# A change to a kernel

A Trainium2 kernel in raw Bass. Each change is traced through the code before it is run; then its result is given, and at the end why.

## The inputs

From the reference program:

~~~python
D_MODEL = 1024
BATCH = 1
SEQ = 256
DEPTH = 2
CHUNK = 64
Q_BLOCK = 128
PLE_DIM = 256
D_FF = 2816
CONV_DIM = 512
CONV_GROUPS = 8
CONV_K = 3
N_HEADS = 8
NOPE_DIM = 128
ROPE_DIM = 64
V_DIM = 128
Q_LORA = 384
KV_LORA = 256
ROPE_THETA = 10000.0
EPS = 1e-6
QK_DIM = NOPE_DIM + ROPE_DIM
ATTN_SCALE = QK_DIM ** -0.5
IN_SPLITS = (CONV_DIM, CONV_DIM, CONV_DIM, Q_LORA, KV_LORA, ROPE_DIM, D_MODEL, D_MODEL)
IN_COLS = sum(IN_SPLITS)
GLA_HEADS = 4
GLA_DK = D_MODEL // 2 // GLA_HEADS
GLA_DV = D_MODEL // GLA_HEADS
GLA_GATE_RANK = 16
GLA_TAU = 16.0
GLA_CHUNK = 64
NSA_HEADS = 16
NSA_GROUPS = 4
NSA_HPG = NSA_HEADS // NSA_GROUPS
NSA_HEAD_DIM = D_MODEL // NSA_HEADS
CMP_BLOCK = 32
CMP_STRIDE = 16
CMP_HIDDEN = 256
SLC_BLOCK = 64
SLC_TOP_N = 16
WINDOW = 512
ROPE_THETA_2 = 500000.0
ROT_DIM = NSA_HEAD_DIM // 4
N_EXPERTS = 16
N_EXPERT_GROUPS = 4
EXPERTS_PER_GROUP = N_EXPERTS // N_EXPERT_GROUPS
TOP_K = 2
D_FF_EXPERT = D_MODEL // 4
DN_ALPHA = (2 * DEPTH) ** 0.25
def setup_inputs(seed=0):
    out = dict(first_inputs(seed))
    for name, value in second_inputs(seed + 1).items():
        if name != "x":
            out[name + "_2"] = value
    return out
def setup_inputs(seed=0):
    import zlib
    import numpy as np
    out = dict(_drawn_inputs(seed))
    spreads = {}
    factors = {'nsa_cmp_pe_2': 2.721}
    for name, (base, spread) in spreads.items():
        noise = np.random.default_rng([zlib.crc32(name.encode()), seed]).standard_normal(out[name].shape)
        drawn = base * np.exp(spread * noise) if base else spread * noise
        out[name] = __import__('jax').numpy.asarray(drawn.astype(out[name].dtype))
    for name, factor in factors.items():
        out[name] = (out[name] * factor).astype(out[name].dtype)
    return out
~~~

## The kernel

This version passes the check below. Parts that the changes do not touch are left out, as marked.

~~~python
import math
from contextlib import ExitStack, contextmanager
import numpy as np
import concourse.bass as bass
from concourse import mybir
F32 = mybir.dt.float32
F32R = mybir.dt.float32r
BF16 = mybir.dt.bfloat16
I32 = mybir.dt.int32
ALU = mybir.AluOpType
ACT = mybir.ActivationFunctionType
AX = mybir.AxisListType
P = 128
T = 256
TT = T // P
D = 1024
KD = D // P
DEPTH = 2
DFF = 2816
CONV = 512
QL, KVL, ROPE, NOPE, VD, NH = 384, 256, 64, 128, 128, 8
QKD = NOPE + ROPE
SCALE = QKD ** -0.5
CHUNK = 64
EPS, LN_EPS = 1e-6, 1e-5
GH, GDK, GDV, GRANK, GTAU = 4, 128, 256, 16, 16.0
NHEADS, NG, HPG, DH = 16, 4, 4, 64
# ... lines 28 to 31 left out
NE, EG = 16, 4
# ... lines 33 to 56 left out
MASK_COLS = 2 * 3 * P
LAYER_SMALL = dict(ffn1=8, mix=8, qn=3, kvn=2, conv=12, ffn2=8, ple=8)
# ... lines 59 to 78 left out
LAYER_AT, _ = offsets(LAYER_SMALL)
# ... lines 80 to 117 left out
    seen = end[None, None, :] <= pos[:, :, None]
# ... lines 119 to 147 left out
def weight_stream(a):
# ... lines 149 to 180 left out
    q, k, v, _, r = np.split(w, np.cumsum([nk, nk, nv, GRANK]), axis=1)
# ... lines 182 to 185 left out
    q, kc, vc, ks, vs, kw, vw, _ = np.split(w, np.cumsum([NHEADS * DH] + [n] * 6), axis=1)
# ... lines 187 to 228 left out
class Seen:
    def __init__(self, who, per_trip):
        self.who, self.per_trip, self.count, self.loops = who, per_trip, {}, []
    def more(self, sem, n=1, tag=""):
        key = sem.name + tag
        self.count[key] = self.count.get(key, 0) + n
        return self.at(sem, tag)
    def at(self, sem, tag=""):
# ... lines 237 to 244 left out
    def loop(self, engine, label, trips):
        before = dict(self.count)
# ... lines 247 to 254 left out
def two_blocks(nc, per_trip, stream, consts, masks, smalls, x_in, p_in, pos_in, out):
    n_units = stream.shape[0]
    with ExitStack() as ctx:
        def sb(name, shape, dt=F32):
            return ctx.enter_context(nc.sbuf_tensor(name, shape, dt))
        def sem(name):
            return ctx.enter_context(nc.semaphore(name))
# ... lines 262 to 276 left out
        mask_bf = sb("mask_bf", [P, MASK_COLS], BF16)
        ident_bf = sb("ident_bf", [P, P], BF16)
        zero = sb("zero", [P, 512], BF16)
        stats = sb("stats", [P, 64])
# ... lines 281 to 283 left out
        y_hi = nc.alloc_sbuf_tensor_at("y_hi", [P, KD, T], F32R, offset=y_at)
        y_lo = nc.alloc_sbuf_tensor_at("y_lo", [P, KD, T], F32R, offset=y_at + 4 * KD * T)
        raw_y = nc.alloc_sbuf_tensor_at("raw_y", [P, 2, UNIT], F32, offset=y_at)
        slots_x = nc.alloc_sbuf_tensor_at("slots_x", [P, BLOCKS, 2, KD, P], F32R, offset=arena_at)
        psa = ctx.enter_context(nc.psum_tensor("psa", [P, 4, 512], F32))
        psd = ctx.enter_context(nc.psum_tensor("psd", [P, 4, 512], F32))
# ... lines 290 to 295 left out
        def view(at, *shape):
            n = math.prod(shape)
            v = arena[:, at:at + n]
            if len(shape) == 1:
                return v
            names = "abcd"[:len(shape)]
            return v.rearrange(f"p ({' '.join(names)}) -> p {' '.join(names)}",
                               **{c: s for c, s in zip(names, shape)})
# ... lines 304 to 312 left out
        ident, ones = const("ident"), const("ones")
# ... lines 314 to 336 left out
        probs1 = view(14860, 3, 384)
# ... lines 338 to 342 left out
        probs_t1 = [t[:].rearrange("p a t -> p (a t)")[:, 0:384] for t in (side, act_gate)]
# ... lines 344 to 382 left out
        parts_bn = stats[:, 0:48].rearrange("p (a j s) -> p a j s", a=TT, s=6)
        tok_mv = stats[:, 48:52].rearrange("p (a s) -> p a s", s=2)
        tok_rstd, tok_shift = stats[:, 52:54], stats[:, 54:56]
        rms_by_token = stats[:, 56:58]
        turn_psd = [psd_of(b) for b in range(4)]
        turn_rest = [psd_of(0), psd_of(1), psa_of(1), psa_of(3)]
        nsa_q = view(0, KD, T)
# ... lines 390 to 396 stand in the diff
        nsa_vc = view(14336, 2, 2, P)
        nsa_hid_rows = view(11264, 2, CHID)
        nsa_s = view(12288, TT, NHEADS, 16)
        nsa_p = view(12800, TT, NHEADS, 16)
        nsa_pt = view(11264, NG, T)
        nsa_probs = view(12288, 3, 384)
        nsa_probs_t = [view(13440 + 384 * i, 384) for i in range(2)]
        nsa_hid = view(15360, 4, 60)
        nsa_kcm = view(15600, 64)
        nsa_kct = view(15664, 64)
# ... lines 407 to 412 stand in the diff
        pool_ready = sem("pool_ready")
        raw_full = [sem(f"raw_full{s}") for s in range(SLOTS + 3)]
        raw_rest = [sem(f"raw_rest{s}") for s in range(SLOTS)]
        hi_done = sem("hi_done")
# ... lines 417 to 433 left out
        xh_ready = sem("xh_ready")
        x_ready = sem("x_ready")
        s_done = sem("s_done")
        nmax_ready = sem("nmax_ready")
        exp_done = sem("exp_done")
        p_ready = sem("p_ready")
        t_done = sem("t_done")
        pt_ready = sem("pt_ready")
        pv_done = sem("pv_done")
        o_done = sem("o_done")
# ... lines 444 to 446 left out
        pt_copied = sem("pt_copied")
        for_act = sem("for_act")
        for_pe = sem("for_pe")
        act_out = sem("act_out")
        pe_out = sem("pe_out")
        pe_to_act = sem("pe_to_act")
# ... lines 453 to 458 stand in the diff
        tok_rstd_ready = sem("tok_rstd_ready")
        shift_ready = sem("shift_ready")
        first_normal, second_normal = sem("first_normal"), sem("second_normal")
# ... lines 462 to 476 left out
        def pair(bank):
            return psa[:, bank, :].rearrange("p (a t) -> p a t", a=2)
# ... lines 479 to 487 left out
        def _(sp):
# ... lines 489 to 541 left out
        def _(pool):
# ... lines 543 to 551 left out
            pool.tensor_copy(ident_bf[:], ident).then_inc(pool_ready, 1)
# ... lines 553 to 555 left out
            for kind in range(2):
                pool.wait_ge(keys_copied, kind + 1)
                pool.tensor_tensor(x32[:, 2 * kind:2 * kind + 2, :], nsa_k32[:, kind],
                                   const("cosk").unsqueeze(1).broadcast_to([P, 2, T]),
                                   ALU.mult).then_inc(keys_by_cos, 1)
# ... lines 561 to 566 stand in the diff
            seen.more(unit_done, SLOTS, "result")
            ring = [0]
            def step(ins):
                ins.then_inc(act_step, 1)
                act.wait_ge(act_step, seen.more(act_step))
            moe_ring = []
            def split_hi():
                s = ring[0] % SLOTS
                ring[0] += 1
                if moe_ring:
# ... lines 577 to 579 left out
                    act.activation(w_hi[:, s, :], raws[r], ACT.Copy).then_inc(hi_done, 2)
# ... lines 581 to 583 left out
                act.activation(w_hi[:, s, UNIT_HALVES[0]], raw[:, s, UNIT_HALVES[0]], ACT.Copy).then_inc(hi_done, 1)
                act.wait_ge(raw_rest[s], seen.more(raw_rest[s], 16))
                act.activation(w_hi[:, s, UNIT_HALVES[1]], raw[:, s, UNIT_HALVES[1]], ACT.Copy).then_inc(hi_done, 1)
            def split_x(pieces, src, hi, to=0):
                for a, b in pieces:
                    act.wait_ge(x32_ready, seen.more(x32_ready))
                    act.activation(hi[:, to + a:to + b, :], src[:, a:b, :], ACT.Copy).then_inc(xh_ready, 1)
            def operand_piece(j, gains, hi):
# ... lines 592 to 594 left out
                ins.then_inc(xh_ready, 1)
# ... lines 596 to 609 left out
            def inverse_root(mean_square, features=D, eps=EPS):
# ... lines 611 to 613 left out
                act.activation(rstd[:], rstd[:], ACT.Exp, scale=-0.5).then_inc(rstd_ready, 1)
            def token_norm(i, z, banks, split=False):
# ... lines 616 to 618 left out
                act.activation(tok_rstd, tok_rstd, ACT.Exp, scale=-0.5).then_inc(tok_rstd_ready, 1)
                act.wait_ge(shift_ready, seen.more(shift_ready))
                for tt in range(TT):
                    ins = act.activation(normal(tt, 1), z(tt, 1), ACT.Identity, scale=tok_rstd[:, tt:tt + 1],
                                         bias=tok_shift[:, tt:tt + 1])
                ins.then_inc(second_normal, 1)
                def scale_and_shift(pair_of):
                    act.wait_ge(turned, seen.more(turned, 2))
                    for k in (2 * pair_of, 2 * pair_of + 1):
                        c = i * KD + k
                        ins = act.activation(h[:, k, :], banks[pair_of][:, (k % 2) * T:(k % 2) * T + T], ACT.Identity,
                                             scale=small("ln_g")[:, c:c + 1], bias=small("ln_b")[:, c:c + 1])
# ... lines 631 to 634 left out
                def high(j):
                    lo, hi = PIECES[j]
                    act.activation(x_hi[:, lo:hi, :], h[:, lo:hi, :], ACT.Copy).then_inc(xh_ready, 1)
# ... lines 638 to 653 left out
            def feed_forward(label, trips, hid_to=y_hi):
                def trip(first):
# ... lines 656 to 668 left out
                    act.activation(hid_to[:, 0:2, :], side[:], ACT.Copy).then_inc(hid_hi, 1)
# ... lines 670 to 674 left out
            def moe(last):
                def tokens_hi(half):
                    for tt in range(TT):
                        act.wait_ge(token_out, seen.more(token_out))
                        act.activation(token_h[:, tt, 512 * half:512 * half + 512], psa[:, 2 * half + tt, :],
                                       ACT.Copy).then_inc(token_hi, 1)
                def slots(k, part):
                    act.wait_ge(gathered, seen.more(gathered))
                    bs = gather_blocks[part]
                    act.activation(slots_x[:, bs, 0, k, :],
                                   gather_banks[(2 * k + part) % 6][:, 0:P * (bs.stop - bs.start)].rearrange(
                                       "p (b s) -> p b s", s=P), ACT.Copy).then_inc(slots_hi, 1)
# ... lines 687 to 690 left out
                def hidden_hi(n):
                    act.wait_ge(moe_turned, seen.more(moe_turned))
                    act.activation(hid_h[:, n % 2], psa[:, 2 + n % 2, 0:SIDE].rearrange("p (k s) -> p k s", k=2),
                                   ACT.Copy).then_inc(moe_hid_hi, 1)
                def out_hi(b):
                    for half in range(2):
# ... lines 697 to 700 left out
                        act.activation(y_h[:, b, 512 * half:512 * half + 512], psd[:, 2 * (b % 2) + half, :],
                                       ACT.Copy).then_inc(moe_out_hi, 1)
# ... lines 703 to 705 left out
                act.activation(logits_t[0:NE, :], psd[0:NE, 0, 0:T], ACT.Copy).then_inc(logits_copied, 1)
# ... lines 707 to 714 left out
                for n in range(TILES):
# ... lines 716 to 719 left out
                    if n == 0:
                        act.wait_ge(one_hot_turned, seen.more(one_hot_turned))
                        act.activation(one_hot_t[:, 0:2, :], psd[:, 2, :].rearrange("p (b t) -> p b t", b=2), ACT.Copy)
                        act.activation(one_hot_t[:, 2:4, :], psa[:, 2, :].rearrange("p (b t) -> p b t", b=2), ACT.Copy)
                        act.activation(one_hot_t[:, 4, :], psa[:, 3, 0:T], ACT.Copy).then_inc(one_hot_copied, 1)
                    if n >= EG and n % EG == 0:
                        out_hi(n // EG - 1)
                    if more or not last:
                        split_hi()
                    hidden_hi(n)
# ... lines 730 to 736 stand in the diff
                        act.wait_ge(nmax_ready, seen.more(nmax_ready))
                        b = 8 * (t % 4)
                        act.activation(probs[:, t % 3, 0:P], psa[:, t % 4, 0:P], ACT.Exp,
                                       bias=stats[:, b + 2:b + 3], scale=scale, accum_out=stats[:, b + 4:b + 5])
                        act.activation(probs[:, t % 3, P:384], psa[:, t % 4, P:384], ACT.Exp,
                                       bias=stats[:, b + 3:b + 4], scale=scale,
                                       accum_out=stats[:, b + 5:b + 6]).then_inc(exp_done, 1)
# ... lines 744 to 751 stand in the diff
            split_hi()
            split_hi()
            squares()
            with seen.loop(act, "layers", DEPTH) as l:
# ... lines 756 to 766 left out
                act.activation(cos1, trig_x[:, 1, :], ACT.Sin).then_inc(act_out, 1)
# ... lines 768 to 772 left out
                act.activation(rstd_low[:], rstd_low[:], ACT.Exp, scale=-0.5).then_inc(rstd_ready, 1)
                units(4)
                split_x([(0, 3)], q_c, y_hi, to=4)
                split_x([(0, 2)], kv_c, y_hi)
                units(4)
                act.wait_ge(for_act, seen.more(for_act))
                act.activation(g_conv, g_conv, ACT.Sigmoid).then_inc(act_out, 1)
                units(4)
                split_x([(0, 4)], conv_c, x_hi)
# ... lines 782 to 788 stand in the diff
                act.activation(x_hi[:, 6:8, :], p_all[:, bass.ds(l * 2, 2), :], ACT.Copy).then_inc(act_out, 1)
                feed_forward("ffn2", FF_TRIPS, x_hi)
                operand(gain("ple"), y_hi)
                units(2, lambda j: act.activation(g_mla[:, 4 * j:4 * j + 4, :], four(j), ACT.Copy).then_inc(gate_out, 1))
# ... lines 793 to 814 left out
            act.activation(gla_t, gla_t, ACT.Ln, bias=1.0).then_inc(act_out, 1)
# ... lines 816 to 819 left out
            act.activation(gla_kend, gla_t, ACT.Exp, scale=1.0 / GTAU).then_inc(act_out, 1)
# ... lines 821 to 825 left out
            for i in range(GH):
                act.wait_ge(pe_to_act, seen.more(pe_to_act))
                act.activation(sq8[:, 2 * i:2 * i + 2, :], pair(i), ACT.Square).then_inc(head_squared, 1)
            logs_and_powers()
            act.wait_ge(stat_done, seen.more(stat_done))
            step(act.activation(gla_rs, psd[:, 0:2, :].rearrange("p a (b t) -> p (a b) t", b=2), ACT.Ln,
                                bias=LN_EPS, scale=1.0 / GDV))
            act.activation(gla_rs, gla_rs, ACT.Exp, scale=-0.5).then_inc(rstd_ready, 1)
# ... lines 834 to 841 left out
            for a in range(2):
# ... lines 843 to 847 left out
                act.activation(by_block(y_hi, a)[:, :, 60:62], pe_both, ACT.Copy).then_inc(xh_ready, 1)
            units(2)
            act.wait_ge(pe_to_act, seen.more(pe_to_act))
            act.activation(nsa_gates, psa[:, 2, 0:96].rearrange("p (a c) -> p a c", a=2),
                           ACT.Sigmoid).then_inc(act_out, 1)
            units(2 + 2 + 1)
            act.wait_ge(for_act, seen.more(for_act))
            act.activation(nsa_hid, nsa_hid, ACT.Silu).then_inc(act_out, 1)
# ... lines 856 to 872 stand in the diff
            moe(last=True)
            token_norm(3, scattered, turn_rest)
        @block.vector
        def _(dve):
# ... lines 877 to 879 left out
            def step(ins):
                ins.then_inc(dve_step, 1)
                dve.wait_ge(dve_step, seen.more(dve_step))
            def mark(signal):
                dve.drain().then_inc(signal, 1)
            def settle():
                dve.drain()
            moe_ring = []
            def split_lo():
                s = ring[0] % SLOTS
                ring[0] += 1
                if moe_ring:
                    r = moe_ring.pop(0)
                    dve.wait_ge(hi_done, seen.more(hi_done, 2))
                    dve.tensor_tensor(w_lo[:, s, :], raws[r], w_hi[:, s, :], ALU.subtract).then_inc(lo_done, 2)
                    return
                for c in UNIT_HALVES:
                    dve.wait_ge(hi_done, seen.more(hi_done))
                    dve.tensor_tensor(w_lo[:, s, c], raw[:, s, c], w_hi[:, s, c], ALU.subtract).then_inc(lo_done, 1)
            def split_x(pieces, src, hi, lo, to=0):
                for a, b in pieces:
                    dve.wait_ge(xh_ready, seen.more(xh_ready))
                    dve.tensor_tensor(lo[:, to + a:to + b, :], src[:, a:b, :], hi[:, to + a:to + b, :],
                                      ALU.subtract).then_inc(x_ready, 1)
            def operand_lo(j, gains, to):
                dve.wait_ge(xh_ready, seen.more(xh_ready))
# ... lines 906 to 909 left out
                ins.then_inc(x_ready, 1)
            def fold_squares():
                dve.wait_ge(sq_ready, seen.more(sq_ready))
                step(dve.tensor_tensor(x32[:, 0:4, :], x32[:, 0:4, :], x32[:, 4:8, :], ALU.add))
                dve.tensor_tensor(x32[:, 0:2, :], x32[:, 0:2, :], x32[:, 2:4, :], ALU.add).then_inc(folded, 1)
# ... lines 915 to 959 left out
            def feed_forward(label, trips, hid=(y_hi, y_lo), after=None):
                def trip(first):
# ... lines 962 to 966 left out
                    times_rstd(act_gate[:], pair(0)).then_inc(gate_scaled, 1)
# ... lines 968 to 976 left out
                    dve.tensor_tensor(hid[1][:, 0:2, :], side[:], hid[0][:, 0:2, :],
                                      ALU.subtract).then_inc(hid_ready, 1)
# ... lines 979 to 983 left out
                for b in range(4):
# ... lines 985 to 990 left out
                    dve.scalar_tensor_tensor(hb, db, 0.5, hb, ALU.mult, ALU.add).then_inc(norm_in, 1)
                    if b > 0:
                        operand_lo(b - 1, *after)
# ... lines 994 to 1003 stand in the diff
                    if t < items:
                        b, s = 8 * (t % 4), t % 4
                        dve.wait_ge(s_done, seen.more(s_done))
                        dve.tensor_reduce(stats[:, b:b + 1], psa[:, s, 0:P], AX.X, ALU.max)
                        step(dve.tensor_reduce(stats[:, b + 1:b + 2], psa[:, s, P:384], AX.X, ALU.max))
                        dve.tensor_scalar(stats[:, b + 2:b + 4], stats[:, b:b + 2], -scale, None,
                                          ALU.mult).then_inc(nmax_ready, 1)
                    if 0 <= t - 1 < items:
                        u = t - 1
# ... lines 1013 to 1020 stand in the diff
                                          ALU.mult).then_inc(p_ready, 1)
            dve.memset(zero[:], 0.0).then_inc(for_pe, 1)
            dve.sem_inc(lo_done, 2 * SLOTS)
# ... lines 1024 to 1026 left out
            settle()
# ... lines 1028 to 1032 left out
            with seen.loop(dve, "layers", DEPTH) as l:
# ... lines 1034 to 1039 left out
                def low(j):
# ... lines 1041 to 1102 left out
                dve.wait_ge(act_out, seen.more(act_out, 2))
# ... lines 1104 to 1294 left out
            def moe(last):
# ... lines 1296 to 1304 left out
                def slots(k, part):
                    bs = gather_blocks[part]
                    dve.wait_ge(slots_hi, seen.more(slots_hi))
                    dve.tensor_tensor(slots_x[:, bs, 1, k, :],
                                      gather_banks[(2 * k + part) % 6][:, 0:P * (bs.stop - bs.start)].rearrange(
                                          "p (b s) -> p b s", s=P),
                                      slots_x[:, bs, 0, k, :].bitcast(F32), ALU.subtract).then_inc(slots_lo, 1)
# ... lines 1312 to 1316 left out
                def hidden_lo(n):
                    dve.wait_ge(moe_hid_hi, seen.more(moe_hid_hi))
                    dve.tensor_tensor(hid_l[:, n % 2], psa[:, 2 + n % 2, 0:SIDE].rearrange("p (k s) -> p k s", k=2),
                                      hid_h[:, n % 2].bitcast(F32), ALU.subtract).then_inc(moe_hid_lo, 1)
                def out_lo(b):
                    for half in range(2):
                        c = slice(512 * half, 512 * half + 512)
                        dve.wait_ge(moe_out_hi, seen.more(moe_out_hi))
                        dve.tensor_tensor(y_l[:, b, c], psd[:, 2 * (b % 2) + half, :], y_h[:, b, c].bitcast(F32),
                                          ALU.subtract).then_inc(moe_out_lo, 1)
# ... lines 1327 to 1329 left out
                bias = small("b_router").unsqueeze(1).broadcast_to([P, TT, NE])
# ... lines 1331 to 1359 left out
                dve.tensor_tensor(r_tmp.rearrange(by_token, a=TT), r_sel.rearrange(by_token, a=TT),
                                  r_den.unsqueeze(2).broadcast_to([P, TT, NE]), ALU.mult).then_inc(gates_ready, 1)
# ... lines 1362 to 1386 left out
            def shifted(kind):
                dst = nsa_c32[:, kind].rearrange("p (q s) t -> p q s t", s=2)
                src = pair(kind)
                low, high = slice(0, DH), slice(DH, P)
                dve.tensor_copy(dst[low, :, 0, :], src[low])
                dve.tensor_copy(dst[high, :, 0, 0:T - 1], src[low, :, 1:T])
                dve.tensor_copy(dst[low, :, 1, :], src[high])
                return dve.tensor_copy(dst[high, :, 1, 0:T - 1], src[high, :, 1:T])
            def rope(dst, n, c, s, products):
                tmp = x32[:, 0:n, :]
                dve.wait_ge(pe_out, seen.more(pe_out))
                dve.tensor_tensor(tmp, dst, c.unsqueeze(1).broadcast_to([P, n, T]), ALU.mult)
                settle()
# ... lines 1400 to 1406 stand in the diff
                    lo, hi = (by_block(part, a)[:, i0:i0 + 8, 0:60].rearrange("p i (c g) -> p i c g", g=NG)
                              for part in (y_lo, y_hi))
                    dve.tensor_tensor(lo, block_tokens(a, i0), hi, ALU.subtract)
                dve.tensor_tensor(by_block(y_lo, a)[:, :, 60:62], pe_both, by_block(y_hi, a)[:, :, 60:62],
                                  ALU.subtract).then_inc(x_ready, 1)
            for kind in range(2):
                units(1, lambda _: shifted(kind))
# ... lines 1414 to 1424 left out
            dve.memset(nsa_ks, 0.0)
            units(1, None)
            tmp = rope(nsa_q, KD, const("cosk"), const("sink"), psd[:].rearrange("p a (b t) -> p (a b) t", b=2))
            step(dve.tensor_tensor(nsa_q, nsa_q, tmp, ALU.add))
            mark(for_pe)
            def hidden_rows(kind, bank):
                return lambda _: dve.tensor_copy(nsa_hid_rows[0:CROWS, kind, :], psa[0:CROWS, bank, 0:CHID])
# ... lines 1432 to 1438 stand in the diff
            g_c = nsa_gates.rearrange("p a (h r) -> p a h r", r=3)
            top, total, share, seen_gate = (nsa_st[:, i, :] for i in range(4))
            dve.tensor_tensor(seen_gate.rearrange(by_head, a=TT), g_c[:, :, :, 0],
                              const("any_key").unsqueeze(2).broadcast_to([P, TT, NHEADS]), ALU.mult)
            units(1, hidden_rows(1, 0))
            units(1, lambda _: dve.tensor_copy(nsa_k32[:, 0], pair(1)))
# ... lines 1445 to 1448 left out
            dve.tensor_tensor(nsa_hid, hid[:, :, 0:60], stats[:, 32:36].unsqueeze(2).broadcast_to([P, 4, 60]),
                              ALU.add).then_inc(for_act, 1)
            dve.wait_ge(act_out, seen.more(act_out))
# ... lines 1452 to 1474 left out
            def rope_keys(kind, dst, products):
                keys, tmp = nsa_k32[:, kind], x32[:, 2 * kind:2 * kind + 2, :]
# ... lines 1477 to 1489 left out
            dve.tensor_tensor(rows_s, rows_s, top.unsqueeze(2).broadcast_to([P, nrow, 16]),
                              ALU.subtract).then_inc(for_act, 1)
            rope_keys(0, nsa_ks, pair(3))
            dve.wait_ge(act_out, seen.more(act_out))
            step(dve.tensor_reduce(total, rows_p, AX.X, ALU.add))
            step(dve.reciprocal(share, total))
            step(dve.tensor_tensor(share, share, seen_gate, ALU.mult))
            dve.tensor_tensor(nsa_rows.rearrange("p a h c -> p (a h) c")[:, :, 0:16], rows_p,
                              share.unsqueeze(2).broadcast_to([P, nrow, 16]), ALU.mult).then_inc(for_pe, 1)
            rope_keys(1, nsa_kw, pair(2))
            mark(for_pe)
# ... lines 1501 to 1510 stand in the diff
            split_lo()
            moe(last=True)
            token_norm(3, scattered, turn_rest, 2)
        @block.tensor
        def _(pe):
# ... lines 1516 to 1524 left out
            def settle(leave=0):
                while len(pending) > leave:
                    signal = pending.pop(0)
                    pe.wait_ge(signal, seen.more(signal))
            def product(out, w, x, first, last, weights_move=False):
                (wh, wl), (xh, xl) = w, x
                for n, (a, b) in enumerate(((wh, xh), (wh, xl), (wl, xh))):
                    lhs, rhs = (b, a) if weights_move else (a, b)
                    ins = pe.matmul(out, lhs, rhs, start=first and n == 0, stop=last and n == 2,
                                    skip_group_check=True)
                return ins
            def parts(s, a, b):
                return w_hi[:, s, a:b], w_lo[:, s, a:b]
            def columns(outs, nk, x, k0=0, first_wait=()):
                s = take()
                n = len(outs)
                for j, out in enumerate(outs):
                    for k in range(nk):
                        if j == 0 and k in first_wait:
                            pe.wait_ge(x_ready, seen.more(x_ready))
# ... lines 1545 to 1551 left out
            def dense(n, nk, blocks, operand, signal=evac, first_wait=(), k0=0, bank=0,
                      acc=psa):
                banks = max(1, blocks // 2)
                for j in range(n):
                    settle(4 // banks - 1)
                    b0 = 2 * ((bank + j * banks) % 4)
                    columns([block_of(b0 + i, acc) for i in range(blocks)], nk, operand, k0,
                            first_wait if j == 0 else ())
                    if signal is not None:
                        pending.append(signal)
            def stat(out, src, n=KD, signal=stat_done, wait=None, every=KD):
                for k in range(n):
                    if wait is not None and k % every == 0:
# ... lines 1565 to 1568 left out
            def keep_warm(n, bank):
                for _ in range(n):
                    pe.matmul(bank, zero[:, 0:P], zero[:], start=True, stop=True, skip_group_check=True)
            def residual(out, tt, ks, first=False):
                for n, k in enumerate(ks):
                    pe.matmul(out[:, n * P:n * P + P], h[:, k, tt * P:tt * P + P], const("alpha_ident"),
                              start=first and n == 0, stop=False, skip_group_check=True)
# ... lines 1576 to 1589 stand in the diff
            def token_norm(banks):
                keep_warm(12, banks[3])
                for half, ready in enumerate((first_normal, second_normal)):
                    pe.wait_ge(ready, seen.more(ready))
# ... lines 1594 to 1599 left out
            def feed_forward(label, trips, operand=x, hid=y):
                def gate_up(bank, waits=()):
                    columns([block_of(2 * bank), block_of(2 * bank + 1)], KD, operand, 0, waits)
# ... lines 1603 to 1630 left out
            def moe():
# ... lines 1632 to 1639 left out
                for j, piece in enumerate(PIECES):
                    ready = (even_normed, odd_normed)[j % 2]
                    pe.wait_ge(ready, seen.more(ready))
# ... lines 1643 to 1660 left out
                pe.matmul(psa[:, 1, n:n + EG], ones, r_win[:, EG:n], start=False, stop=True,
                          skip_group_check=True).then_inc(ranked, 1)
# ... lines 1663 to 1704 left out
                def scatter(piece, blocks):
                    half, tt = piece // 2, piece % 2
                    for b in blocks:
                        for y_part in (y_h, y_l):
                            ins = pe.matmul(scatter_banks[piece], one_hot_t[:, b, tt * P:tt * P + P],
                                            y_part[:, b, 512 * half:512 * half + 512],
                                            start=b == 0 and y_part is y_h, stop=b == EG and y_part is y_l,
                                            skip_group_check=True)
# ... lines 1713 to 1717 left out
                for b in range(BLOCKS):
                    for tt in range(TT):
                        ins = pe.matmul(psd[:, 3, b * NE:b * NE + NE], one_hot_f[:, tt, b * P:b * P + P],
                                        r_tmp[:, tt * NE:tt * NE + NE], start=b == 0 and tt == 0, stop=tt == 1,
                                        skip_group_check=True)
# ... lines 1723 to 1741 left out
                down(TILES - 1)
                for piece in range(4):
                    residual(scatter_banks[piece], piece % 2, range(4 * (piece // 2), 4 * (piece // 2) + 4))
                for piece in range(4):
# ... lines 1746 to 1756 stand in the diff
                        for n, (a, b) in enumerate(terms):
                            ins = pe.matmul(out[:, P * tt:P * tt + keys], a, b, start=False,
                                            stop=tt == 1 and n == len(terms) - 1, skip_group_check=True)
                    ins.then_inc(s_done, 1)
                def turn(t):
                    pe.wait_ge(p_ready, seen.more(p_ready))
                    for i in range(3):
                        ins = pe.transpose(psd[:, t % 2, P * i:P * i + P], probs[:, t % 3, P * i:P * i + P], ident)
# ... lines 1765 to 1786 stand in the diff
                    if t == 2:
                        settle()
                    if 0 <= t - 2 < items:
# ... lines 1790 to 1797 stand in the diff
            seen.more(norm_in, 4)
            seen.more(sq_ready)
            with seen.loop(pe, "layers", DEPTH):
                feed_forward("ffn1", FF_TRIPS)
                for j, n in enumerate((2, 1, 2, 2)):
                    dense(1, KD, n, x, first_wait=STARTS if j == 0 else (), bank=j)
# ... lines 1804 to 1810 left out
                pe.wait_ge(x_ready, seen.more(x_ready, 2))
# ... lines 1812 to 1830 left out
                dense(2, 4, 4, x, first_wait=(0,), acc=psd)
# ... lines 1832 to 1842 left out
                dense(4, KD, 2, x, signal=None, first_wait=STARTS)
# ... lines 1844 to 1848 left out
                for j in range(4):
                    if j == 2:
                        settle()
                    dense(1, KD, 2, y, signal=None, first_wait=STARTS if j == 0 else (), bank=j)
# ... lines 1853 to 1857 left out
            dense(1, KD, 2, x, first_wait=STARTS)
# ... lines 1859 to 1917 left out
            for i in range(GH):
                for dv in range(2):
                    v0 = i * GDV + dv * P
                    for tt in range(TT):
                        pe.matmul(psa[:, i, dv * T + tt * P:dv * T + tt * P + P], gla_v[:, tt, v0:v0 + P],
                                  gla_scores[:, 2 * i + tt, :], start=dv == 0 and tt == 0, stop=False,
                                  skip_group_check=True)
# ... lines 1925 to 1936 left out
            for bank in range(4):
                pe.wait_ge(heads_read, bank + 1)
# ... lines 1939 to 1949 left out
            dense(2 + 4, KD, 2, x, first_wait=STARTS)
# ... lines 1951 to 1966 left out
            pe.wait_ge(x_ready, seen.more(x_ready))
# ... lines 1968 to 1973 left out
            pe.wait_ge(x_ready, seen.more(x_ready))
# ... lines 1975 to 2021 left out
            for gr in range(NG):
                for tt in range(TT):
                    ins = pe.transpose(psd[:, 2 + gr // 2, (gr % 2) * T + tt * P:(gr % 2) * T + tt * P + P],
                                       nsa_rows[:, tt, 4 * gr:4 * gr + 4, :].rearrange("p a c -> p (a c)"), ident)
# ... lines 2026 to 2044 stand in the diff
def kernel(**inputs):
    import concourse.bacc as bacc
    from concourse.bass_utils import run_bass_kernel_spmd
    a = {name: np.asarray(v) for name, v in inputs.items()}
# ... lines 2049 to 2072 left out
~~~

## The check

Each version is built for the chip and then run in the instruction-level simulator with its race detector on. The run must end, and the outputs must be finite and agree with the reference within bounds. A version can fail by a data race, a semaphore race, a deadlock, NaN or inf, wrong values, a read of memory that it has not written, or a refusal by the build. The simulator fills memory that was never written with NaN and refuses most reads of bytes that still belong to an earlier tile.

## Change 1, to the kernel above

~~~diff
--- before.py
+++ after.py
@@ -390,7 +390,9 @@
         nsa_ks = view(2048, 2, 2, T)
         nsa_kw = view(3072, 2, 2, T)
         nsa_rows = view(4096, TT, NHEADS, 32)
-        nsa_v = view(6144, 2, TT, NG, 192)
+        nsa_v = view(6144, 2, TT, NG, DH)
+        nsa_parts = view(7168, 2, 2 * T)
+        nsa_sum = view(8192, 2, T)
         nsa_k32 = view(9216, 2, 2, T)
         nsa_c32 = view(11264, 2, NG, T)
         nsa_hidr = view(13312, 2, NG, P)
@@ -407,6 +409,8 @@
         nsa_kc = view(15728, 2, 2, 16)
         nsa_gates = view(15984, TT, 48)
         nsa_st = view(16080, 4, 32)
+        nsa_top = view(16208, 4, 2)
+        nsa_den, nsa_share = view(16216, 2, 8), view(16232, 2, 8)
         stream_in = sem("stream_in")
         inputs_in = sem("inputs_in")
         consts_in = sem("consts_in")
@@ -453,6 +457,7 @@
         dve_step = sem("dve_step")
         act_step = sem("act_step")
         heads_read = sem("heads_read")
+        parts_ready, summed, o_summed = sem("parts_ready"), sem("summed"), sem("o_summed")
         h_scaled, r_scaled = sem("h_scaled"), sem("r_scaled")
         z_done = sem("z_done")
         moments_known = sem("moments_known")
@@ -561,6 +566,11 @@
             pool.wait_ge(arena_free, 2)
             pool.iota(slot_ids, [[1, BLOCKS * P]], base=0, channel_multiplier=0,
                       allow_small_or_imprecise_dtypes=True).then_inc(ids_ready, 1)
+            for i in range(KD):
+                pool.wait_ge(parts_ready, i + 1)
+                parts = nsa_parts[:, i % 2].rearrange("p (x b d) -> p x b d", b=2, d=DH)
+                pool.tensor_tensor(nsa_sum[:, i % 2].rearrange("p (x d) -> p x d", d=DH), parts[:, :, 0, :],
+                                   parts[:, :, 1, :], ALU.add).then_inc(summed, 1)
         @block.scalar
         def _(act):
             seen = Seen("act", per_trip)
@@ -730,7 +740,7 @@
                     if more:
                         split_hi()
                 out_hi(BLOCKS - 1)
-            def attention(items, scale, probs, probs_t, per_out):
+            def attention(items, scale, probs, probs_t):
                 act.preload_act_table(ACT.Exp)
                 for t in range(items + 4):
                     if t < items:
@@ -744,8 +754,8 @@
                     if 0 <= t - 2 < items:
                         act.wait_ge(t_done, seen.more(t_done))
                         act.activation(probs_t[t % 2], psd[:, t % 2, 0:384], ACT.Copy).then_inc(pt_ready, 1)
-                    if 0 <= t - 4 and (t - 4) % per_out == per_out - 1:
-                        i = (t - 4) // per_out
+                    if 0 <= t - 4:
+                        i = t - 4
                         act.wait_ge(pv_done, seen.more(pv_done))
                         act.activation(y_hi[:, i, :], psd[:, 2 + i % 2, 0:T], ACT.Copy).then_inc(xh_ready, 1)
             operand(gain_in, x_hi)
@@ -782,7 +792,7 @@
                 act.wait_ge(for_act, seen.more(for_act))
                 act.activation(g_mla, g_mla, ACT.Sigmoid).then_inc(act_out, 1)
                 units(3 + 1 + 1 + 2)
-                attention(NH, SCALE, probs1, probs_t1, 1)
+                attention(NH, SCALE, probs1, probs_t1)
                 pieces_behind(lambda j: split_x([PIECES[j]], merged, x_hi))
                 pieces_behind(lambda j: operand_piece(j, gain("ffn2"), y_hi))
                 squares()
@@ -856,17 +866,34 @@
             units(1)
             act.preload_act_table(ACT.Exp)
             act.wait_ge(for_act, seen.more(for_act))
-            act.activation(nsa_p, nsa_s, ACT.Exp, scale=DH ** -0.5).then_inc(act_out, 1)
+            act.activation(nsa_p, nsa_s, ACT.Exp).then_inc(act_out, 1)
             units(1)
             split_hi()
             act.wait_ge(unit_done, seen.more(unit_done, tag="result"))
             for tt in range(TT):
-                ins = act.activation(nsa_v[:, :, tt, :, DH:2 * DH],
+                ins = act.activation(nsa_v[:, :, tt],
                                      psa[:, tt, :].rearrange("p (b g d) -> p b g d", b=2, g=NG), ACT.Copy)
             ins.then_inc(evac, 1)
             act.wait_ge(pe_to_act, seen.more(pe_to_act))
             act.activation(nsa_pt, four(1, psd), ACT.Copy).then_inc(pt_copied, 1)
-            attention(2 * NHEADS, DH ** -0.5, nsa_probs, nsa_probs_t, 4)
+            items = 2 * NHEADS
+            for t in range(items + 7):
+                if t < items:
+                    i, branch, side_of = t // 4, t % 4 // 2, t % 2
+                    c = 2 * side_of + branch
+                    act.wait_ge(nmax_ready, seen.more(nmax_ready))
+                    act.activation(nsa_probs[:, t % 3, 0:P], psa[:, t % 3, 0:P], ACT.Exp,
+                                   bias=nsa_top[:, t % 4, 0:1], accum_out=nsa_den[:, i % 2, c:c + 1])
+                    act.activation(nsa_probs[:, t % 3, P:384], psa[:, t % 3, P:384], ACT.Exp,
+                                   bias=nsa_top[:, t % 4, 1:2],
+                                   accum_out=nsa_den[:, i % 2, 4 + c:5 + c]).then_inc(exp_done, 1)
+                if 0 <= t - 2 < items:
+                    act.wait_ge(t_done, seen.more(t_done))
+                    act.activation(nsa_probs_t[t % 2], psd[:, t % 2, 0:384], ACT.Copy).then_inc(pt_ready, 1)
+                if t >= 10 and (t - 10) % 4 == 0:
+                    i = (t - 10) // 4
+                    act.wait_ge(o_summed, seen.more(o_summed))
+                    act.activation(y_hi[:, i, :], psa[:, 3, 0:T], ACT.Copy).then_inc(xh_ready, 1)
             units(4)
             token_norm(2, projected, turn_psd)
             split_hi()
@@ -994,10 +1021,10 @@
                 operand_lo(3, *after)
             def copy_to(dst, width=2):
                 return lambda j: dve.tensor_copy(dst[:, 2 * j:2 * j + width, :], pair(j % 4)[:, 0:width, :])
-            def attention(items, scale, probs, gate=None, per_out=1):
+            def attention(items, scale, probs):
                 for t in range(items + 5):
-                    if 0 <= t - 5 and (t - 5) % per_out == per_out - 1:
-                        i = (t - 5) // per_out
+                    if 0 <= t - 5:
+                        i = t - 5
                         dve.wait_ge(xh_ready, seen.more(xh_ready))
                         dve.tensor_tensor(y_lo[:, i, :], psd[:, 2 + i % 2, 0:T], y_hi[:, i, :],
                                           ALU.subtract).then_inc(o_done, 1)
@@ -1013,8 +1040,6 @@
                         b = 8 * (u % 4)
                         dve.wait_ge(exp_done, seen.more(exp_done))
                         step(dve.reciprocal(stats[:, b + 6:b + 8], stats[:, b + 4:b + 6]))
-                        if gate is not None:
-                            step(dve.tensor_tensor(stats[:, b + 6:b + 8], stats[:, b + 6:b + 8], gate(u), ALU.mult))
                         pu = probs[:, u % 3, :]
                         dve.tensor_scalar(pu[:, 0:P], pu[:, 0:P], stats[:, b + 6:b + 7], None, ALU.mult)
                         dve.tensor_scalar(pu[:, P:384], pu[:, P:384], stats[:, b + 7:b + 8], None,
@@ -1400,7 +1425,8 @@
                 step(dve.tensor_tensor(dst, products, s.unsqueeze(1).broadcast_to([P, n, T]), ALU.mult))
                 return tmp
             def query_to(j):
-                return lambda _: dve.tensor_copy(nsa_q[:, 2 * j:2 * j + 2, :], pair((2 + j) % 4))
+                return lambda _: dve.tensor_scalar(nsa_q[:, 2 * j:2 * j + 2, :], pair((2 + j) % 4), DH ** -0.5,
+                                                    None, ALU.mult)
             def block_low(a):
                 dve.wait_ge(xh_ready, seen.more(xh_ready))
                 for i0 in (0, 8):
@@ -1432,7 +1458,6 @@
             units(1, hidden_rows(0, 3))
             dve.memset(nsa_kw, 0.0)
             dve.memset(nsa_rows, 0.0)
-            dve.memset(nsa_v, 0.0)
             units(1, None)
             dve.wait_ge(act_out, seen.more(act_out))
             by_head = "p (a h) -> p a h"
@@ -1501,10 +1526,32 @@
             mark(arena_free)
             units(1, None)
             seen.more(unit_done, tag="result")
-            def branch_gate(t):
-                head, branch = t // 2, t % 2
-                return g_c[:, :, head, 1 + branch]
-            attention(2 * NHEADS, DH ** -0.5, nsa_probs, branch_gate, per_out=4)
+            items = 2 * NHEADS
+            for t in range(items + 8):
+                if t >= 11 and (t - 11) % 4 == 0:
+                    i = (t - 11) // 4
+                    dve.wait_ge(xh_ready, seen.more(xh_ready))
+                    dve.tensor_tensor(y_lo[:, i, :], psa[:, 3, 0:T], y_hi[:, i, :], ALU.subtract).then_inc(o_done, 1)
+                if t < items:
+                    dve.wait_ge(s_done, seen.more(s_done))
+                    dve.tensor_reduce(nsa_top[:, t % 4, 0:1], psa[:, t % 3, 0:P], AX.X, ALU.max, negate=True)
+                    dve.tensor_reduce(nsa_top[:, t % 4, 1:2], psa[:, t % 3, P:384], AX.X, ALU.max,
+                                      negate=True).then_inc(nmax_ready, 1)
+                if t >= 6 and (t - 6) % 4 == 0 and t - 6 < items:
+                    i = (t - 6) // 4
+                    share = nsa_share[:, i % 2]
+                    dve.wait_ge(exp_done, seen.more(exp_done, 4))
+                    step(dve.reciprocal(share, nsa_den[:, i % 2]))
+                    by_part = share.rearrange("p (a s b) -> p a s b", a=TT, s=2)
+                    dve.tensor_tensor(by_part, by_part, g_c[:, :, 2 * i:2 * i + 2, 1:3], ALU.mult)
+                if t >= 7 and (t - 7) % 4 == 0 and t - 7 < items:
+                    i = (t - 7) // 4
+                    settle()
+                    dve.wait_ge(pv_done, seen.more(pv_done))
+                    dve.tensor_tensor(nsa_parts[:, i % 2].rearrange("p (x d) -> p x d", d=DH),
+                                      psd[:, 2 + i % 2, :].rearrange("p (x d) -> p x d", d=DH),
+                                      nsa_share[:, i % 2].unsqueeze(2).broadcast_to([P, 8, DH]),
+                                      ALU.mult).then_inc(parts_ready, 1)
             split_lo()
             units(4, projected_moments)
             token_norm(2, projected, turn_psd, 4)
@@ -1576,14 +1623,16 @@
             def projected_residual(bank):
                 for tt in range(TT):
                     residual(psa[:, bank, tt * T:tt * T + T], tt, (2 * bank, 2 * bank + 1), first=tt == 0)
-            def out_projection(first_wait=()):
+            def out_projection(first_wait=(), ready=x_ready, late_residual=False):
                 for j in range(4):
                     s = take()
+                    if j == 3 and late_residual:
+                        projected_residual(3)
                     for tt in range(TT):
                         t0 = slice(tt * P, tt * P + P)
                         for k in range(KD):
                             if j == 0 and tt == 0 and k in first_wait:
-                                pe.wait_ge(x_ready, seen.more(x_ready))
+                                pe.wait_ge(ready, seen.more(ready))
                             ins = product(psa[:, j, tt * T:tt * T + T], parts(s, k * SIDE, k * SIDE + SIDE),
                                           (y_hi[:, k, t0], y_lo[:, k, t0]), False, k == KD - 1, True)
                     ins.then_inc(unit_done, 1)
@@ -1746,11 +1795,15 @@
                     if piece % 2 == 0:
                         pe.wait_ge(moe_out_lo, seen.more(moe_out_lo))
                     scatter(piece, (EG,)).then_inc(z_done, 1)
-            def attention(items, mask, scores, lhs_v, probs, probs_t, per_out=1, before=None, meanwhile=None):
+            def diagonal(out, mask):
+                by_tile = "p (x c) -> p x c"
+                pe.matmul(out.rearrange(by_tile, c=P)[:, 0:3:2, :], ident_bf[:],
+                          mask_bf[:, mask * 384:mask * 384 + 384].rearrange(by_tile, c=P)[:, 0:3:2, :], start=True,
+                          stop=False, skip_group_check=True)
+            def attention(items, mask, scores, lhs_v, probs, probs_t):
                 def score(t):
                     out = psa[:, t % 4, 0:384]
-                    pe.matmul(out, ident_bf[:], mask_bf[:, mask * 384:mask * 384 + 384], start=True, stop=False,
-                              skip_group_check=True)
+                    diagonal(out, mask)
                     for tt in range(TT):
                         keys = P * (tt + 1)
                         terms = scores(t, tt, keys)
@@ -1765,22 +1818,13 @@
                     ins.then_inc(t_done, 1)
                 def weigh(t):
                     pe.wait_ge(pt_ready, seen.more(pt_ready))
-                    first, last = t % per_out == 0, t % per_out == per_out - 1
-                    i = t // per_out
-                    if first and i >= 2:
+                    if t >= 2:
                         pe.wait_ge(o_done, seen.more(o_done))
-                    out = psd[:, 2 + i % 2, 0:T]
-                    opened = False
-                    if first and before is not None:
-                        pe.matmul(out, *before(i), start=True, stop=False, skip_group_check=True)
-                        opened = True
+                    out = psd[:, 2 + t % 2, 0:T]
                     v0, v1 = lhs_v(t)
-                    pe.matmul(out, v0, probs_t[t % 2][:, 0:T], start=first and not opened, stop=False,
-                              skip_group_check=True)
-                    ins = pe.matmul(out[:, P:T], v1, probs_t[t % 2][:, T:384], start=False, stop=last,
-                                    skip_group_check=True)
-                    if last:
-                        ins.then_inc(pv_done, 1)
+                    pe.matmul(out, v0, probs_t[t % 2][:, 0:T], start=True, stop=False, skip_group_check=True)
+                    pe.matmul(out[:, P:T], v1, probs_t[t % 2][:, T:384], start=False, stop=True,
+                              skip_group_check=True).then_inc(pv_done, 1)
                 for t in range(items + 3):
                     if t < items:
                         score(t)
@@ -1790,8 +1834,6 @@
                         turn(t - 2)
                     if 0 <= t - 3:
                         weigh(t - 3)
-                if meanwhile is not None:
-                    meanwhile()
                 pe.wait_ge(o_done, seen.more(o_done, 2))
             pe.wait_ge(for_pe, seen.more(for_pe))
             keep_warm(44, psa_of(2))
@@ -2026,19 +2068,62 @@
             ins.then_inc(pe_to_act, 1)
             settle()
             pe.wait_ge(for_pe, seen.more(for_pe))
-            pe.wait_ge(pt_copied, 1)
-            def nsa_scores(t, tt, keys):
-                head, branch = t // 2, t % 2
-                k = (nsa_ks, nsa_kw)[branch]
-                return [(nsa_q[:, head // 2, tt * P:tt * P + P], k[:, head // 8, head % 2, 0:keys])]
-            def nsa_values(t):
-                head, branch = t // 2, t % 2
-                c = DH if head % 2 == 0 else 0
-                return [nsa_v[:, branch, k, 2 * (head // 8) + head % 2, c:c + P] for k in range(TT)]
-            attention(2 * NHEADS, 1, nsa_scores, nsa_values, nsa_probs, nsa_probs_t, 4,
-                      lambda j: (nsa_vc[:, j // 4, j % 2, :], nsa_pt[:, j // 2, :]),
-                      meanwhile=lambda: [projected_residual(bank) for bank in range(4)])
-            out_projection()
+            def nsa_score(t):
+                i, branch, side_of = t // 4, t % 4 // 2, t % 2
+                out = psa[:, t % 3, 0:384]
+                diagonal(out, 1)
+                for tt in range(TT):
+                    keys = P * (tt + 1)
+                    ins = pe.matmul(out[:, P * tt:P * tt + keys], nsa_q[:, i, tt * P:tt * P + P],
+                                    (nsa_ks, nsa_kw)[branch][:, i // 4, side_of, 0:keys], start=False, stop=tt == 1,
+                                    skip_group_check=True)
+                ins.then_inc(s_done, 1)
+            def nsa_turn(t):
+                pe.wait_ge(exp_done, seen.more(exp_done))
+                for i in range(3):
+                    ins = pe.transpose(psd[:, t % 2, P * i:P * i + P], nsa_probs[:, t % 3, P * i:P * i + P], ident)
+                ins.then_inc(t_done, 1)
+            def nsa_weigh(t):
+                i, branch, side_of = t // 4, t % 4 // 2, t % 2
+                if t == 0:
+                    pe.wait_ge(pt_copied, 1)
+                pe.wait_ge(pt_ready, seen.more(pt_ready))
+                if t % 4 == 0 and i >= 2:
+                    pe.wait_ge(parts_ready, seen.more(parts_ready))
+                turned_p = nsa_probs_t[t % 2]
+                v0, v1 = (nsa_v[:, branch, k, 2 * (i // 4) + side_of, :] for k in range(TT))
+                c = P * side_of + DH * branch
+                low, high = psd[:, 2 + i % 2, c:c + DH], psd[:, 2 + i % 2, T + c:T + c + DH]
+                pe.matmul(low, turned_p[:, 0:P], v0, start=True, stop=True, skip_group_check=True)
+                pe.matmul(high, turned_p[:, P:T], v0, start=True, stop=False, skip_group_check=True)
+                ins = pe.matmul(high, turned_p[:, T:384], v1, start=False, stop=True, skip_group_check=True)
+                if t % 4 == 3:
+                    ins.then_inc(pv_done, 1)
+            def nsa_gather(i):
+                if i >= 1:
+                    pe.wait_ge(o_done, seen.more(o_done))
+                out = psa[:, 3, 0:T]
+                pe.matmul(out, nsa_vc[:, i // 4, i % 2, :], nsa_pt[:, i // 2, :], start=True, stop=False,
+                          skip_group_check=True)
+                pe.wait_ge(summed, seen.more(summed))
+                for tt in range(TT):
+                    ins = pe.matmul(out[:, tt * P:tt * P + P], nsa_sum[:, i % 2, tt * P:tt * P + P], ident,
+                                    start=False, stop=tt == 1, skip_group_check=True)
+                ins.then_inc(o_summed, 1)
+            items = 2 * NHEADS
+            for t in range(items + 6):
+                if t < items:
+                    nsa_score(t)
+                if 0 <= t - 2 < items:
+                    nsa_turn(t - 2)
+                if 0 <= t - 3 < items:
+                    nsa_weigh(t - 3)
+                if t == items + 3:
+                    for bank in range(3):
+                        projected_residual(bank)
+                if t >= 9 and (t - 9) % 4 == 0:
+                    nsa_gather((t - 9) // 4)
+            out_projection((KD - 1,), o_done, late_residual=True)
             token_norm(turn_psd)
             moe()
             token_norm(turn_rest)
~~~

### Trace

1. Hunks in diff order.
- Views: `nsa_v` shrinks to (2,TT,NG,DH). `nsa_parts`, `nsa_sum`, `nsa_top`, `nsa_den` and `nsa_share` are new.
- Semaphores: `parts_ready`, `summed`, `o_summed` are new.
- Pool: eight adds of `nsa_parts` into `nsa_sum`.
- ACT: `attention` loses `per_out`, and the exp of `nsa_s` loses its scale. `nsa_v` is written at 64 columns a group. A new 39-trip loop writes probs, `nsa_den`, `probs_t` and `y_hi`.
- DVE: `attention` loses the gate, `query_to` scales, and `memset(nsa_v)` goes. A new 40-trip loop waits on `s_done`, `exp_done`, `pv_done` and `xh_ready`.
- PE: `out_projection` takes a semaphore, and `diagonal` masks two blocks of three. `attention` is simplified, and `nsa_score`, `nsa_turn`, `nsa_weigh` and `nsa_gather` are new. Banks are psa 0-2 for scores, psa 3 for output, psd 0-1 for turned probs, psd 2-3 for parts.

2. Space. `nsa_v` is 1024 elements, 6144 to 7168. `nsa_parts` ends at 8192 and `nsa_sum` at 8704, all inside the old `nsa_v` range that ended at 9216. `nsa_st` ends at 16208, `nsa_top` at 16216, `nsa_den` at 16232, `nsa_share` at 16248. The arena's length and the place of `slot_ids` are left out, so nothing is concluded about the last 40 elements.

3. `diagonal`. Does skipping block 1 lose a value? `start=True` clears the bank's bits and writes columns 0:128 and 256:384. For tt=1 the matmul covers 128:384 with `start=False`: block 1 has its bit clear and is overwritten, block 2 accumulates. The Trainium skill's PSUM page gives this element behaviour. Block 1 is queries 128-255 against keys 0-127, which a causal mask leaves at zero. The mask data is left out, but a causal or chunk-causal one fits the split of the keys.

4. Scale. `query_to` multiplies q by 0.125 and rope is linear, so both the compressed scores and the branch scores carry the factor once. The exps have no scale and the bias is the negated maximum. This closes.

5. `nsa_weigh` layout. For t=5: i=1, branch=0, side=1, c=128. `low` is 128:192 of psd bank 3 and `high` is 384:448. `low` is finished in one matmul. `high` opens with `start=True` and its second matmul follows directly, so no other start clears its bits in between. Column block x = 4*tt + 2*side + branch, the same index as `nsa_den` columns c and 4+c and as `by_part` against `g_c[..., 2i:2i+2, 1:3]`. The Pool sum leaves (tt, side, d), and the matmul with `ident` turns that into [side*64+d, query]. The layout is right. Pool touches SBUF only, which is legal.

6. Reuse of buffers, assuming each wait names the right increment. `parts[i%2]` is rewritten at DVE trip 4i+7, just after `xh_ready` for i-1. That follows `o_summed` i-1, which follows `summed` i-1. `nsa_sum` is guarded by the same chain. psa 3 is guarded by `o_done` before gather i>=1: seven waits plus one in `out_projection` make eight increments. Score t reuses bank t%3 after turn(t-3), which waits for exp t-3. `nsa_share` has `step` after the reciprocal and `settle()` before the multiply. No circular wait appears: gather(0) at PE trip 9 needs DVE trip 7, which needs scores 0-7 and weigh(3), all issued earlier.

7. Do the waits name the right increments? A wait value comes from `key = sem.name + tag`, `self.count[key] = self.count.get(key, 0) + n`: it counts what this engine's own `seen` has asked for. Each object is made per engine, as in `Seen("act", per_trip)`. The final attention comes after `with seen.loop(..., "layers", DEPTH)`, whose body ran the first attention twice.

8. `exp_done`. ACT increments it in the first attention, `.then_inc(exp_done, 1)`, NH=8 times a layer, 16 in all. DVE waits on it there, so DVE's count carries 16 forward. On PE, the printed first attention's `turn` has `pe.wait_ge(p_ready, seen.more(p_ready))`, and neither `score` nor `weigh` names `exp_done`. The new `nsa_turn` has `pe.wait_ge(exp_done, seen.more(exp_done))`. With PE's count at 0, turn(0) waits for 1, turn(1) for 2, and turn(15) for 16. The semaphore already stands at 16.

9. Could something bring PE's count up? No hunk adds a catch-up such as the `seen.more(norm_in, 4)` that PE makes before its loop. The body of `loop` is left out; it takes `before = dict(self.count)`, which fits scaling this engine's own counts by trips and has nothing to scale for a key PE never asked for.

10. Effect. At PE trip 2 turn(0) reads `nsa_probs[:, 0, ...]`. PE has issued scores 0 to 2, and no effective wait ties it to ACT's exp 0, which needs `s_done`, two DVE reductions and `nmax_ready` first. ACT's write and PE's transpose read of the same bytes are unordered. Score(3) then writes psa bank 0 while DVE or ACT may still read it, since turn(0) was its only guard.

11. `pv_done` has the same fault. ACT alone waited on it in the first attention, 8 a layer, so it stands at 16. DVE's new `dve.wait_ge(pv_done, seen.more(pv_done))` asks for 1 to 8 and always passes. At DVE trip 7 nothing then orders the read of psd bank 2 after weigh(3): `s_done` for score 7 follows weigh(3) in PE order only by one slot (weigh(3) is at PE trip 6, score 7 at trip 7), so this one is covered by TensorE's in-order matmuls. The `exp_done` fault has no such cover.

12. Other counts: `o_done` on PE and `xh_ready`, `s_done` and `exp_done` on DVE were all waited on by the same engines in the first attention. `p_ready` is simply unused later. `parts_ready`, `summed` and `o_summed` are new and start at 0.

13. Weighing. Layout, scaling, bits and reuse hold. The decisive fault is PE's stale `exp_done` count: transposes 0 to 15 are let through by increments of the earlier layers, and the probs are read while ACT still has to write them. It is met at turn(0) on every schedule. The forecast is a data race between ACT and PE on `nsa_probs`, with the psa score banks next. The remaining doubt is the unprinted bookkeeping of `Seen`.

Verdict before the run: it fails with a data race (chance of passing: 16 in 100).

### Result

The version failed with a data race.

~~~text
PsumBankConflict: PSUM bank conflict (core 0): DVE READ(psa) and the earlier PE WRITE(psa) both use PSUM bank 0, partitions 0-31, and nothing orders them: the earlier instruction is PE instruction #12556 and engine DVE is only synchronized with PE instructions through #12544.
Prior Instruction I-10773 :  PE Matmult out=[dt.float32@psa_set+128:[[2048, 128], [1, 256]]] in=[dt.float32@arena_49_set+3328:[[16384, 128], [1, 256]], dt.float32@arena_49_set+128:[[16384, 128], [1, 128]]] start_tensor_calc=False stop_tensor_calc=True tile_size=(128, 128) tile_position=(0, 0)  update:S[s_done]++1
Current Instruction I-4648 : DVE TensorReduce wait:S[s_done]>=17 out=[dt.float32@arena_49_set+16208:[[16384, 128], [1, 1]]] in=[dt.float32@psa_set:[[2048, 128], [1, 128]]] op=AluOpType.max axis=AxisListType.X negate=True 
~~~

## Trying a fix

Steps 8 and 10 found this: DVE's `s_done>=17` is score 0, and PE #12556, reading `nsa_kw` at 3328, is score 3 in the same psa bank 0. PE must count 16 earlier `exp_done`; DVE likewise 16 `pv_done`, since step 11's cover lapses at i=7, where no `s_done` wait remains.

~~~diff
--- before.py
+++ after.py
@@ -1528,4 +1528,5 @@
             seen.more(unit_done, tag="result")
             items = 2 * NHEADS
+            seen.more(pv_done, DEPTH * NH)
             for t in range(items + 8):
                 if t >= 11 and (t - 11) % 4 == 0:
@@ -2069,4 +2070,5 @@
             settle()
             pe.wait_ge(for_pe, seen.more(for_pe))
+            seen.more(exp_done, DEPTH * NH)
             def nsa_score(t):
                 i, branch, side_of = t // 4, t % 4 // 2, t % 2
~~~

Turn 0 now waits for `exp_done` 17, so score 3 follows both reads of bank 0, and DVE waits for `pv_done` 17 to 24. ACT and PE make 32 and 8 further increments, so every wait can be met. The printed trips show no circular wait, and 16248 fits the arena row of 16384. What remains is unprinted `Seen` bookkeeping or a hidden overlap in the reused arena. A pass is likely. Chance of passing: 86 in 100.

The patched version passed the check.

The pass bears out the two added counts together; no run tested either alone, and the patched version was not run on a chip. The patch cures the fault: turn 0 waits for this attention's exp 0, and the last `pv_done` wait for weigh(31). It adds no instruction and gives up nothing of the change. The `pv_done` race at i = 7 was read from the code, since no run reported it.

## Why change 1 failed

The deciding rule is in the printed `Seen`: `more` adds only to its own `self.count`, so increments that an engine never counted satisfy its first waits. Before the change PE's `turn` waited on `p_ready` and ACT alone waited on `pv_done`, each with a current count. By the Trainium skill's PSUM page a chip would be harmed too: score 3 can overwrite scores not yet read, or collide with the read (not run).

The trace in hindsight. The forecast was right. Steps 8 and 10 decided it, score 3 on bank 0 included.

Step 13, "on `nsa_probs`, with the psa score banks next": the message names psa. DVE's read precedes `nmax_ready`, hence ACT's exp 0. It also blames turns 0 to 15, but from turn 2 `nsa_weigh(t-2)` waits on `pt_ready`, issued after exp t on ACT.

Step 11, "so this one is covered": true for i = 0 to 6. For i = 7 the read is at DVE trip 35, past the last `s_done` wait; score 31 is at PE trip 31, weigh(31) at 34, and `xh_ready` reaches only gather(6), trip 33. No run reported that race; the patched version closes it with `seen.more(pv_done, DEPTH * NH)`.

Step 9 guessed at the unprinted `loop`; the results agree with its guess.

To carry over. When a change makes an engine wait on a semaphore that it did not wait on before, compare that engine's own starting count with the increments of earlier phases, and test any claimed substitute guard on the last trip too.
